# A change to a kernel

A Trainium2 kernel in Tile for eight cores. Each change is traced through the code before it is run; then its result is given, and at the end why.

## The inputs

From the reference program:

~~~python
D_MODEL = 1024
BATCH = 1
SEQ = 512
DEPTH = 1
DEC_BATCH = 1
DEC_SEQ = 1024
PAST_LEN = 128
MIX_WIDTH = D_MODEL
FNET_WIDTH = MIX_WIDTH // 2
FNET_GROUPS = 4
FNET_GROUP_DIM = FNET_WIDTH // FNET_GROUPS
HGRN_WIDTH = MIX_WIDTH - FNET_WIDTH
HGRN_HEADS = 4
HGRN_DK = 128
HGRN_DV = HGRN_WIDTH // HGRN_HEADS
QK_WIDTH = HGRN_HEADS * HGRN_DK
V_WIDTH = HGRN_HEADS * HGRN_DV
IN_WIDTH = FNET_WIDTH + 3 * QK_WIDTH + 2 * V_WIDTH
CHUNK = 64
N_EXPERTS = 16
EC_CAPACITY_FACTOR = 2
D_FF_EXPERT = 2 * D_MODEL
RMS_EPS = 1e-6
kernel_name = "fnet_hgrn2_expert_choice_hybrid_encoder"
_drawn_inputs = setup_float32
def setup_float32(seed: int = 0) -> dict:
    key = jax.random.key(0)
    ks = jax.random.split(key, 15)
    f32 = jnp.float32
    def dense(k, shape, fan_in):
        return jax.random.normal(k, shape, f32) * fan_in ** -0.5
    def gain(k, shape):
        return 1.0 + 0.02 * jax.random.normal(k, shape, f32)
    return {
        "x_prompt": jax.random.normal(ks[0], (BATCH, SEQ, D_MODEL), f32),
        "x_sample": jax.random.normal(ks[1], (DEC_BATCH, DEC_SEQ, D_MODEL), f32),
        "norm_mix": gain(ks[2], (DEPTH, D_MODEL)),
        "w_in": dense(ks[3], (DEPTH, D_MODEL, IN_WIDTH), D_MODEL),
        "w_fnet": dense(ks[4], (DEPTH, FNET_GROUPS, FNET_GROUP_DIM, FNET_GROUP_DIM), FNET_GROUP_DIM),
        "lb_fwd": 1.0 + 0.1 * jax.random.normal(ks[5], (DEPTH, QK_WIDTH), f32),
        "lb_bwd": 1.0 + 0.1 * jax.random.normal(ks[6], (DEPTH, QK_WIDTH), f32),
        "hgrn_out_norm": gain(ks[7], (DEPTH, HGRN_DV)),
        "w_out": dense(ks[8], (DEPTH, MIX_WIDTH, D_MODEL), MIX_WIDTH),
        "norm_ffn": gain(ks[9], (DEPTH, D_MODEL)),
        "w_router": dense(ks[10], (DEPTH, D_MODEL, N_EXPERTS), D_MODEL),
        "w_gate": dense(ks[11], (DEPTH, N_EXPERTS, D_MODEL, D_FF_EXPERT), D_MODEL),
        "w_up": dense(ks[12], (DEPTH, N_EXPERTS, D_MODEL, D_FF_EXPERT), D_MODEL),
        "w_down": dense(ks[13], (DEPTH, N_EXPERTS, D_FF_EXPERT, D_MODEL), D_FF_EXPERT),
        "norm_final": gain(ks[14], (D_MODEL,)),
    }
def setup_float32(seed=0):
    import zlib
    import numpy as np
    out = dict(_drawn_inputs(seed))
    spreads = {}
    factors = {'norm_mix': 3.246, 'hgrn_out_norm': 5.335, 'norm_ffn': 3.715, 'norm_final': 2.872}
    for name, (base, spread) in spreads.items():
        noise = np.random.default_rng([zlib.crc32(name.encode()), seed]).standard_normal(out[name].shape)
        drawn = base * np.exp(spread * noise) if base else spread * noise
        out[name] = __import__('jax').numpy.asarray(drawn.astype(out[name].dtype))
    for name, factor in factors.items():
        out[name] = (out[name] * factor).astype(out[name].dtype)
    return out
def setup_inputs():
    return {k: jnp.asarray(v).astype(jnp.bfloat16) for k, v in setup_float32(0).items()}
~~~

## The kernel

This version passes the check below. Parts that the changes do not touch are left out, as marked.

~~~python
import numpy as np
import concourse.bass as bass
import concourse.tile as tile
from concourse import mybir
from concourse.kernels.custom_comms.mesh import tile_mesh_allgather_device, tile_mesh_alltoall_device
F32 = mybir.dt.float32
F16 = mybir.dt.float16
BF16 = mybir.dt.bfloat16
ACT = mybir.ActivationFunctionType
ALU = mybir.AluOpType
AX = mybir.AxisListType
GROUPS = [list(range(8))]
D, KT = 1024, 8
NS, NP = 512, 256
NT = NS + NP
NCH = 6
DBG = None
def input_shard_spec():
    return {
        "x_prompt": (None, "hbm", None),
        "x_sample": (None, "hbm", None),
        "w_gate": (None, ("core_a", "core_b", "hbm"), None, None),
        "w_up": (None, ("core_a", "core_b", "hbm"), None, None),
        "w_down": (None, ("core_a", "core_b", "hbm"), None, None),
    }
def _tables():
# ... lines 27 to 31 left out
    masks = [((s >> (l + 1)) == (t >> (l + 1))) & (((s >> l) & 1) != ((t >> l) & 1)) for l in range(7)]
    masks.append(s == t)
    masks = np.stack(masks, 1).astype(np.float64).reshape(128, 1024)
    tri = (s < t).astype(np.float64)
# ... lines 36 to 39 left out
    def dft(n, rows):
        a = 2 * np.pi * (np.outer(np.arange(n), np.arange(n)) % n) / n
        m = np.stack([np.cos(a), -np.sin(a)], 1)
        return m.reshape(2, rows, 128, 2, n).transpose(0, 2, 1, 3, 4).reshape(2, 128, rows * 2 * n).astype(np.float16)
# ... lines 44 to 47 left out
def kernel(tc, ins, outs):
    nc = tc.nc
    v_, s_, g_, te, sy = nc.vector, nc.scalar, nc.gpsimd, nc.tensor, nc.sync
    def dbg(name, ap):
        if DBG is not None:
            t = nc.dram_tensor("dbg_" + name, list(ap.shape), ap.dtype, kind="Internal")
            sy.dma_start(out=t[:], in_=ap)
            DBG.append("dbg_" + name)
    c16_np, dftS_np, dftP_np, per_np, id32_np = _tables()
    c16_d = nc.inline_tensor(c16_np, "c16")
# ... lines 58 to 68 left out
    with es:
        cp = es.enter_context(tc.tile_pool(name="const", bufs=1))
        wp = es.enter_context(tc.tile_pool(name="w", bufs=8))
        ps = es.enter_context(tc.tile_pool(name="ps", bufs=2, space=bass.MemoryType.PSUM))
        def mm(shape, dt=F32):
            return ps.tile(shape, dt, name="mm", tag="mm", bufs=2)
        def tp(shape, dt=F16):
            return ps.tile(shape, dt, name="tp", tag="tp", bufs=2)
        def acc(shape, dt=F32):
            return ps.tile(shape, dt, name="acc", tag="acc", bufs=1)
        c16 = cp.tile([128, c16_np.shape[1]], F16, name="c16")
# ... lines 80 to 83 left out
        id32 = cp.tile([128, 128], F32, name="id32")
        eps = cp.tile([128, 1], F32, name="eps")
        v_.memset(eps[:], 1e-6)
        per = cp.tile([128, 2], F32, name="per")
        m01 = per[:, 0:2]
        nmv = cp.tile([128, 2, KT], BF16, name="nmv")
        nmf = cp.tile([128, 2, KT], F32, name="nmf")
        on_ = cp.tile([128, 1], BF16, name="on_")
        mo = cp.tile([128, 2], F32, name="mo")
        wr = cp.tile([128, KT, 16], BF16, name="wr")
        wrn = cp.tile([128, KT, 16], F16, name="wrn")
        nlb = cp.tile([128, D], BF16, name="nlb")
        x1s = cp.tile([128, D], F16, name="x1s")
        x1p = cp.tile([128, D], F16, name="x1p")
        def wtile(pool=None):
            return wp.tile([128, 4096], BF16, name="w", tag="w") if pool is None else pool.tile([128, 4096], BF16, name="w2", tag="w2")
        W = {}
        def keep_busy(n, pool=None):
            p = (pool or tp)([128, 512], F32)
            for _ in range(n):
                te.matmul(p[:], lhsT=ident, rhs=c16[:, 0:512], start=True, stop=True)
        def rsqrt(out, ms, P):
            s_.activation(out=out, in_=ms, func=ACT.Sqrt, bias=eps[0:P, 0:1])
            v_.reciprocal(out=out, in_=out)
        dmy = cp.tile([128, 8], F32, name="dmy")
        def warm(i, func, src):
            s_.activation(out=dmy[:, i:i + 1], in_=src, func=func, scale=0.0, bias=eps[:, 0:1])
        def load_w(e, which, q, pool=None):
            src = ins[which][0, e]
            t = wtile(pool)
            if which == "w_down":
                v = t[:].rearrange("p (k d) -> p k d", k=4)
                sap = src[q * 512:(q + 1) * 512, :].rearrange("(k p) d -> p k d", p=128)
            else:
                v = t[:].rearrange("p (k f) -> p k f", k=8)
                sap = src[:, q * 512:(q + 1) * 512].rearrange("(k p) f -> p k f", p=128)
            W[(e, which, q)] = v
            sy.dma_start(out=v, in_=sap)
        mix = ExitStack()
        mp = mix.enter_context(tc.tile_pool(name="mix", bufs=1))
        early = ExitStack()
        ep = early.enter_context(tc.tile_pool(name="early", bufs=1))
        xt = [ep.tile([128, D], BF16, name=f"x{i}") for i in range(6)]
        wsec = [ep.tile([128, KT, 128], BF16, name=f"ws{i}") for i in range(4)]
        wvg = ep.tile([128, KT, 256], BF16, name="wvg")
        wsrc = ins["w_in"][0].rearrange("(k p) (s c) -> p k s c", p=128, c=512)
        def load_x(i):
            sy.dma_start(out=xt[i][:], in_=ins["x_sample"][0, i * 128:(i + 1) * 128, :] if i < 4 else ins["x_prompt"][0, (i - 4) * 128:(i - 3) * 128, :])
        def load_sec(q, dst, eng):
            eng.dma_start(out=dst, in_=wsrc[:, :, q, bass.ds(hh * 128, 128)])
        wf = mp.tile([128, 128], BF16, name="wf")
        xos = mp.tile([128, D], BF16, name="xos")
        xop = mp.tile([128, D], BF16, name="xop")
# ... lines 137 to 169 left out
        for q in range(2):
            t = wtile()[:].rearrange("p (k d) -> p k d", k=4)
            sy.dma_start(out=t, in_=ins["w_out"][0, q * 512:(q + 1) * 512, :].rearrange("(k p) d -> p k d", p=128))
            wo.append(t)
        sy.dma_start(out=nlb[:], in_=ins["norm_final"][:].rearrange("(o d) -> o d", o=1).partition_broadcast(128))
        load_w(0, "w_gate", 0)
        sp_order.close()
        E_ = mybir.EngineType
        man = ExitStack()
        man.enter_context(tc.manual_schedule(engines={E_.DVE, E_.Activation, E_.PE, E_.Pool}))
        warm(0, ACT.Sigmoid, eps[:, 0:1])
        cold = cp.tile([128, 512], F16, name="cold")
        v_.memset(cold[:], 0.0)
        mhalf = cp.tile([128, 4], F32, name="mhalf")
        v_.memset(mhalf[:], -0.5)
        A5 = mp.tile([128, NCH, 128], F16, name="A5")
        A6 = mp.tile([128, NCH, 128], F16, name="A6")
        g_.memset(A5[:], 0.0)
        g_.memset(A6[:], 0.0)
        pc = mm([128, 512])
        def warm_pe(n):
            for _ in range(n):
                te.matmul(pc[:], lhsT=cold[:, 0:128], rhs=cold[:], start=True, stop=True)
        warm_pe(6)
        identb = cp.tile([128, 128], BF16, name="identb")
        v_.tensor_copy(out=identb[:], in_=ident)
        v_.tensor_copy(out=nmf[:, 0, :], in_=nmv[:, 0, :])
        ss = ep.tile([128, 6], F32, name="ss")
        rs = ep.tile([128, 6], F32, name="rs")
        rsB = ep.tile([128, NT], F32, name="rsB")
        xT = ep.tile([128, KT, NT], F16, name="xT")
        def square(i, on_act):
            junk = ep.tile([128, D], BF16, name="junk", tag="junk", bufs=2)
            if on_act:
                s_.activation(out=junk[:], in_=xt[i][:], func=ACT.Square, scale=1.0 / 32, accum_out=ss[:, i:i + 1])
            else:
                v_.scalar_tensor_tensor(out=junk[:], in0=xt[i][:], scalar=1.0 / D, in1=xt[i][:], op0=ALU.mult, op1=ALU.mult, accum_out=ss[:, i:i + 1])
        def x_in(i):
            pt = (tp, tp, acc, mm, tp, tp)[i]([128, KT, 128], BF16)
            for k in range(KT):
                te.transpose(pt[:, k, :], xt[i][:, k * 128:(k + 1) * 128], identb[:])
            return pt
        def x_out(i, pt, on_act):
            (s_.copy if on_act else v_.tensor_copy)(out=xT[:, :, i * 128:(i + 1) * 128], in_=pt[:])
        def fold(w):
            g_.tensor_tensor(out=w.bitcast(F16), in0=w, in1=nmf[:, 0, :].rearrange("p (k o) -> p k o", o=1).to_broadcast([128, KT, 128]), op=ALU.mult)
        def spread(a, b):
            p = acc([128, b - a, 128], F32)
            for i in range(a, b):
                te.matmul(p[:, i - a, :], lhsT=rs[:, i:i + 1].to_broadcast([128, 128]), rhs=id32[:], start=True, stop=True)
            s_.copy(out=rsB[:, a * 128:b * 128], in_=p[:].rearrange("p a b -> p (a b)"))
        def inv_rms(a, b):
            g_.tensor_scalar(out=rs[:, a:b], in0=ss[:, a:b], scalar1=1e-6, scalar2=None, op0=ALU.add)
            g_.tensor_tensor(out=rs[:, a:b], in0=rs[:, a:b], in1=mhalf[:, 0:b - a], op=ALU.pow)
        square(0, True)
        pt0 = x_in(0)
# ... lines 226 to 246 left out
        mark = cp.tile([1, 64], F32, name="mark")
        @contextmanager
        def sp_after(ap, hops=1):
            for h in range(hops):
                src = ap if h == 0 else mark[0:1, 16 * (h - 1):16 * h].bitcast(ap.dtype)[:, 0:ap.shape[1]]
                ins_ = sy.dma_start(out=mark[0:1, 16 * h:16 * (h + 1)].bitcast(ap.dtype)[:, 0:ap.shape[1]], in_=src)
            with tc.issue_after(ins_.ins):
                yield
        def proj_part(p, sec, a, b, k0=0, k1=KT):
            for k in range(k0, k1):
                te.matmul(p[:, a:b], lhsT=wsec[sec][:].bitcast(F16)[:, k, :], rhs=xT[:, k, a:b], start=(k == 0), stop=(k == KT - 1))
        def proj_T(sec):
            p = mm([128, NT])
            proj_part(p, sec, 0, 512)
            proj_part(p, sec, 512, 768)
            return p
        def scaled(p):
            z = ep.tile([128, NT], F32, name="z", tag="z", bufs=2)
            for a, b in ((0, 512), (512, 768)):
                v_.tensor_tensor(out=z[:, a:b], in0=p[:, a:b], in1=rsB[:, a:b], op=ALU.mult)
            return z
        ff = mp.tile([128, NT], F32, name="ff")
        fb = mp.tile([128, NT], F32, name="fb")
        KR = mp.tile([128, NT], F16, name="KR")
        KP = mp.tile([128, NT], F16, name="KP")
        QP = mp.tile([128, NT], F16, name="QP")
        QR = mp.tile([128, NT], F16, name="QR")
        q16 = mp.tile([128, NT], F16, name="q16")
        kd = mp.tile([128, NT], F16, name="kd")
        uT = mp.tile([128, NT], F16, name="uT")
        vt = mp.tile([128, NCH, 128], F16, name="vt")
        gate = mp.tile([128, NCH, 128], F32, name="gate")
        sg = mp.tile([128, NT], F32, name="sg")
        pre = mp.tile([128, 2, NCH], F32, name="pre")
        CW = mp.tile([128, 256], F16, name="CW")
        ab = mp.tile([128, NCH, 256], F16, name="ab")
        sendF = mp.tile([128, 8, 192], F16, name="sendF")
        recvX = mp.tile([128, 8, 512], F16, name="recvX")
        recvF = mp.tile([128, 8, 192], F16, name="recvF")
        recvS = mp.tile([128, 8, 128], F16, name="recvS")
        recvP = mp.tile([128, 8, 64], F16, name="recvP")
        affS = cp.tile([128, 8, 17], F32, name="affS")
        affP = cp.tile([128, 8, 17], F32, name="affP")
        h2d = nc.dram_tensor("h2d", [1536, D], F16, kind="Internal")
# ... lines 291 to 293 left out
        def vg(c0, n):
            p = (mm if n == 4 else tp)([128, n, 256], F32)
            for c in range(n):
                for k in range(KT):
                    te.matmul(p[:, c, :], lhsT=xT[:, k, (c0 + c) * 128:(c0 + c + 1) * 128], rhs=wvg[:].bitcast(F16)[:, k, :], start=(k == 0), stop=(k == KT - 1))
            return p
        def vt_out(p, c0, cs):
            for c in cs:
                s_.activation(out=vt[:, c0 + c, :], in_=p[:, c, 0:128], func=ACT.Copy, scale=rs[:, c0 + c:c0 + c + 1])
        def gate_sig(p, c0, cs):
            for c in cs:
                s_.activation(out=gate[:, c0 + c, :], in_=p[:, c, 128:256], func=ACT.Sigmoid, scale=rs[:, c0 + c:c0 + c + 1])
        def vg_act(p, c0, cs):
            vt_out(p, c0, cs)
            gate_sig(p, c0, cs)
        def vg_mul(p, c0, cs):
            for c in cs:
                v_.scalar_tensor_tensor(out=gate[:, c0 + c, :], in0=p[:, c, 128:256], scalar=rs[:, c0 + c:c0 + c + 1], in1=gate[:, c0 + c, :], op0=ALU.mult, op1=ALU.mult)
        def f_ab(c0):
            p = tp([128, 2, 256], F32)
            for c in range(2):
                te.matmul(p[:, c, :], lhsT=uT[:, (c0 + c) * 128:(c0 + c + 1) * 128], rhs=CW[:], start=True, stop=True)
            def out():
                for c in range(2):
                    s_.activation(out=ab[:, c0 + c, :], in_=p[:, c, :], func=ACT.Copy, scale=rs[:, c0 + c:c0 + c + 1])
            return out
        fill, post = [], []
        def f_evac():
            while post:
                post.pop(0)()
        def f_fill(n):
            for _ in range(min(n, len(fill))):
                fill.pop(0)()
        def f_dft(b):
            hold = {}
            steps = [(kt, cs) for kt in range(4 if b < 2 else 2) for cs in range(2)]
            def one(i, kt, cs):
                if i == 0:
                    hold["p"] = tp([128, 512], F32)
                p = hold["p"]
                rhs = (dS, dS2)[kt // 2][:, kt % 2, cs, b * 512:(b + 1) * 512] if b < 2 else dP[:, kt, cs, :]
                te.matmul(p[:], lhsT=ab[:, kt + (4 if b == 2 else 0), cs * 128:(cs + 1) * 128], rhs=rhs, start=(i == 0), stop=(i == len(steps) - 1))
                if i == len(steps) - 1:
                    post.append(lambda: evac(p))
            def evac(p):
                if True:
                    if b < 2:
                        s_.activation(out=sF[:, :, b, 0:128], in_=p[:].rearrange("p (h n) -> p h n", h=4), func=ACT.Copy, scale=float(1024 ** -0.5))
                    else:
                        for j in range(2):
                            s_.activation(out=sF[:, :, j, 128:192], in_=p[:, j * 256:(j + 1) * 256].rearrange("p (h n) -> p h n", h=4), func=ACT.Copy, scale=float(512 ** -0.5))
            for i, (kt, cs) in enumerate(steps):
                fill.append(lambda i=i, kt=kt, cs=cs: one(i, kt, cs))
        TFs, TBs, Kxs = [ff], [fb], []
        def vw(t, m):
            return t[:].rearrange("p (b s m) -> p b s m", s=2, m=m)
        def upd(t, side, T, m, eng):
            nb = NT // (2 * m)
            o = vw(t, m)[:, :, side, :]
            Tv = T[:].rearrange("p (b s) -> p b s", s=2)
            eng.tensor_tensor(out=o, in0=o, in1=Tv[:, :, 1 - side:2 - side].to_broadcast([128, nb, m]), op=ALU.mult)
        def decay(T, nm_, l, eng):
            T2 = mp.tile([128, NT // (2 << l)], F32, name=f"{nm_}{l}")
            Tv = T[l][:].rearrange("p (b s) -> p b s", s=2)
            eng.tensor_tensor(out=T2[:], in0=Tv[:, :, 0], in1=Tv[:, :, 1], op=ALU.mult)
            T.append(T2)
        ccs = ExitStack()
        cc = ccs.enter_context(tc.collective(replica_groups=GROUPS, shared_outs=[recvX[:], recvF[:], recvS[:], recvP[:], affS[:], affP[:], h2dS, h2dP], sems=8, stream="mix"))
        def send(i, dst, src, how, arrive):
            inc = cc.remote_dma_broadcast_einops(dst, src, remote_sem=cc.sems[i], **how)
            return lambda: cc.wait_inc(cc.sems[i], inc, acquire=[arrive])
# ... lines 365 to 381 left out
        for l in range(7):
            Kxs.append(mp.tile([128, NT], F16, name=f"Kx{l}"))
        def kx_f(l):
            s_.copy(out=vw(Kxs[l], 1 << l)[:, :, 0, :], in_=vw(KR, 1 << l)[:, :, 0, :])
        def kx_b(l):
            g_.tensor_copy(out=vw(Kxs[l], 1 << l)[:, :, 1, :], in_=vw(KP, 1 << l)[:, :, 1, :])
        z = scaled(p)
        s_.activation(out=ff[:], in_=z[:], func=ACT.Sigmoid)
# ... lines 390 to 392 left out
        for l in range(2):
            decay(TFs, "TF", l, v_)
        upd(KR, 0, TFs[0], 1, v_)
        kx_f(1)
        for l in range(2, 5):
            decay(TFs, "TF", l, v_)
        z = scaled(p3)
        upd(KR, 0, TFs[1], 2, v_)
        s_.activation(out=fb[:], in_=z[:], func=ACT.Sigmoid)
        s_.activation(out=KP[:], in_=z[:], func=ACT.Sigmoid, scale=-1.0)
        for l in range(5, 7):
            decay(TFs, "TF", l, v_)
        kx_f(2)
        decay(TBs, "TB", 0, v_)
        decay(TBs, "TB", 1, v_)
        pvp = pq = ab0 = ab2 = None
        for l in range(7):
            m = 1 << l
            kx_b(l)
            if l == 0:
                v_.tensor_tensor(out=kd[:], in0=kd[:], in1=KP[:], op=ALU.add)
                s_.copy(out=uT[:], in_=pu[:])
                s_.copy(out=CW[:], in_=p_cw[:])
                ab0 = f_ab(0)
                pq = acc([128, NT])
                proj_part(pq, 1, 0, 512)
                proj_part(pq, 1, 512, 768)
                ab2 = f_ab(2)
            if l >= 2:
                upd(KR, 0, TFs[l], m, v_)
                if l < 6:
                    kx_f(l + 1)
            upd(KP, 1, TBs[l], m, v_)
            if 1 <= l < 6:
                decay(TBs, "TB", l + 1, g_)
            if l == 3:
                vg_act(pvs, 0, (0,))
            if l == 4:
                vg_act(pvs, 0, (1,))
            if l == 5:
                vg_act(pvs, 0, (2, 3))
        z = scaled(pq)
        ab0()
        Kt, pts = [], []
        for d, Ks in ((0, KR), (1, KP)):
            pts.append(tp([128, 1024], F16))
            for c in range(NCH):
                te.transpose(pts[d][:, c * 128:(c + 1) * 128], Ks[:, c * 128:(c + 1) * 128], ident)
            Kt.append(mp.tile([128, NCH, 128], F16, name=f"Kt{d}"))
            if d == 0:
                ab2()
        pvp = vg(4, 2)
        s_.copy(out=Kt[0][:].rearrange("p a b -> p (a b)"), in_=pts[0][:, 0:768])
        v_.tensor_copy(out=Kt[1][:].rearrange("p a b -> p (a b)"), in_=pts[1][:, 0:768])
        s_.activation(out=sg[:], in_=z[:], func=ACT.Sigmoid)
        vg_mul(pvs, 0, (0, 1, 2, 3))
        v_.tensor_tensor(out=q16[:], in0=z[:], in1=sg[:], op=ALU.mult)
        v_.tensor_tensor(out=QP[:], in0=q16[:], in1=ff[:], op=ALU.mult)
        vt_out(pvp, 4, (0, 1))
        for d, (T, order) in enumerate(((TFs[7], orders[0]), (TBs[7], orders[1]))):
            for seq in order:
                g_.tensor_copy(out=pre[:, d, seq[0]:seq[0] + 1], in_=m01[:, 1 - d:2 - d])
                for n, c in list(enumerate(seq))[1:]:
                    g_.tensor_tensor(out=pre[:, d, c:c + 1], in0=pre[:, d, seq[n - 1]:seq[n - 1] + 1], in1=T[:, seq[n - 1]:seq[n - 1] + 1], op=ALU.mult)
        g_.tensor_tensor(out=QR[:], in0=q16[:], in1=fb[:], op=ALU.mult)
        for b in range(3):
            f_dft(b)
        St = {}
        xsend = mp.tile([128, 4, 128], F16, name="xsend")
        Us, first = [], {}
        for d in (1, 0):
            U = mm([128, NCH, 128]) if d == 0 else acc([128, NCH, 128])
            for c in range(NCH):
                te.matmul(U[:, c, :], lhsT=Kt[d][:, c, :], rhs=vt[:, c, :], start=True, stop=True)
            Us.insert(0, U)
        for ti, seq in enumerate(orders[1]):
            first[(1, ti)] = mp.tile([128, 128], F32, name=f"S1{seq[0]}")
            s_.copy(out=first[(1, ti)][:], in_=Us[1][:, seq[0], :])
        U0 = mp.tile([128, NCH, 128], F32, name="U0")
        s_.copy(out=U0[:], in_=Us[0][:])
        Us[0] = U0
        for ti, seq in enumerate(orders[0]):
            first[(0, ti)] = U0[:, seq[0], :]
        gate_sig(pvp, 4, (0, 1))
        warm(2, ACT.Sqrt, eps[:, 0:1])
        def s_chain(d):
            T = (TFs[7], TBs[7])[d]
            for ti, seq in enumerate(orders[d]):
                St[(d, seq[0])] = None
                prev = first[(d, ti)][:] if d else first[(d, ti)]
                for n, c in list(enumerate(seq))[1:]:
                    nxt = xsend[:, d * 2 + ti, :] if n == len(seq) - 1 else mp.tile([128, 128], F32, name=f"S{d}{c}")[:]
                    v_.scalar_tensor_tensor(out=nxt, in0=prev, scalar=T[:, c:c + 1], in1=Us[d][:, c, :], op0=ALU.mult, op1=ALU.add)
                    St[(d, c)] = prev
                    prev = nxt
        early.close()
        kqs = ExitStack()
        kq = kqs.enter_context(tc.tile_pool(name="rank", bufs=1, side="right"))
        md = mix.enter_context(tc.tile_pool(name="mid", bufs=1))
        sendS = md.tile([128, 8, 128], F16, name="sendS")
        sendP = md.tile([128, 8, 64], F16, name="sendP")
        Sin = md.tile([128, 512], F16, name="Sin")
        S16s = {}
        def s_in():
            g_.tensor_copy(out=Sin[:], in_=recvX[:, bass.ds(peer, 1), :].rearrange("p o f -> p (o f)"))
        def s_start(c):
            for d in range(2):
                S16 = S16s[(d, c)] = md.tile([128, 128], F16, name=f"S16{d}{c}")
                si = Sin[:, (d * 2 + c // 4) * 128:(d * 2 + c // 4 + 1) * 128]
                if St[(d, c)] is None:
                    s_.activation(out=S16[:], in_=si, func=ACT.Copy, scale=pre[:, d, c:c + 1])
                else:
                    v_.scalar_tensor_tensor(out=S16[:], in0=si, scalar=pre[:, d, c:c + 1], in1=St[(d, c)], op0=ALU.mult, op1=ALU.add)
        def states():
            for c in range(NCH):
                for d in range(2):
                    te.matmul(oacc[:, c, :], lhsT=(QP, QR)[d][:, c * 128:(c + 1) * 128], rhs=S16s[(d, c)][:], start=False, stop=(d == 1), skip_group_check=True)
        if True:
            def scores(lvl):
                p = mm([128, NCH, 128])
                for side, Q in ((0, QR), (1, QP)):
                    if lvl == 7:
                        if side:
                            for c in range(NCH):
                                te.matmul(p[:, c, :], lhsT=kd[:, c * 128:(c + 1) * 128], rhs=q16[:, c * 128:(c + 1) * 128], start=True, stop=True)
                        continue
                    m = 1 << lvl
                    nb = 64 // m
                    for c in range(NCH):
                        te.matmul(p[:, c, :].rearrange("p (b s m) -> p b s m", s=2, m=m)[:, :, side, :], lhsT=Kxs[lvl][:, c * 128:(c + 1) * 128],
                                  rhs=vw(Q, m)[:, c * nb:(c + 1) * nb, side, :], start=True, stop=True)
                return p
            def evac(p, lvl):
                if lvl in (5, 6):
                    A = (A5, A6)[lvl - 5]
                    m = 1 << lvl
                    for b in range(128 // m):
                        s_.copy(out=A[b * m:(b + 1) * m, :, (b ^ 1) * m:((b ^ 1) + 1) * m], in_=p[b * m:(b + 1) * m, :, (b ^ 1) * m:((b ^ 1) + 1) * m])
                else:
                    A = md.tile([128, NCH, 128], F16, name="A", tag="A", bufs=4)
                    s_.copy(out=A[:], in_=p[:])
                    v_.tensor_tensor(out=A[:], in0=A[:], in1=masks[:, lvl:lvl + 1, :].to_broadcast([128, NCH, 128]), op=ALU.mult)
                return A
            def apply(A, lvl):
                for c in range(NCH):
                    te.matmul(oacc[:, c, :], lhsT=A[:, c, :], rhs=vt[:, c, :], start=(lvl == 7 and c in (0, 4)), stop=False, skip_group_check=True)
            s_chain(1)
            vg_mul(pvp, 4, (0, 1))
            s_chain(0)
            got_x = send(0, recvX[:], xsend[:].rearrange("p a b -> p (a b)"), ALLG, recvX[:])
            p7 = scores(7)
            ab4 = f_ab(4)
            ab4()
            pend = []
            for l in range(7):
                p = scores(l)
                upd(QR, 0, TBs[l], 1 << l, v_ if l > 4 else g_)
                upd(QP, 1, TFs[l], 1 << l, v_)
                if l == 0:
                    pend.append((evac(p7, 7), 7))
                    oacc = acc([128, NCH, 128])
                if l == 5:
                    f_evac()
                pend.append((evac(p, l), l))
                f_evac()
                if l:
                    apply(*pend.pop(0))
                f_fill(1 if l else 4)
                if l == 4:
                    got_x()
                    s_in()
                if l >= 5:
                    for c in range(3 * l - 15, 3 * l - 12):
                        s_start(c)
            apply(*pend.pop(0))
            f_fill(2)
            apply(*pend.pop(0))
            states()
            f_fill(20)
        with sp_after(xsend[0:1, 1, 0:16]):
            load_w(0, "w_up", 0)
            load_w(0, "w_gate", 1)
        g_.tensor_scalar(out=mo[:], in0=m01, scalar1=on_[:, 0:1], scalar2=None, op0=ALU.mult)
        g_.tensor_copy(out=nmf[:, 1, :], in_=nmv[:, 1, :])
        g_.tensor_tensor(out=wrn[:], in0=wr[:], in1=nmf[:, 1, :].rearrange("p (k o) -> p k o", o=1).to_broadcast([128, KT, 16]), op=ALU.mult)
        yF = md.tile([128, 4, 256], F16, name="yF")
        def y_f():
            got_f()
            rv = recvF[:].rearrange("p (h j) f -> p h j f", j=2)
            v_.tensor_tensor(out=yF[:, :, 0:128], in0=rv[:, :, 0, 0:128], in1=rv[:, :, 1, 0:128], op=ALU.add)
            g_.tensor_tensor(out=yF[:, :, 128:192], in0=rv[:, :, 0, 128:192], in1=rv[:, :, 1, 128:192], op=ALU.add)
            g_.tensor_copy(out=yF[:, :, 192:256], in_=yF[:, :, 128:192])
        og = md.tile([128, NCH, 128], F32, name="og")
        oss = md.tile([128, NCH], F32, name="oss")
        y16 = md.tile([128, NCH, 128], F16, name="y16")
        rb = ExitStack()
        dp = rb.enter_context(tc.tile_pool(name="disp", bufs=1, side="right"))
        po = {}
        def norm_gate(part, c0, c1, between=None):
            osq = md.tile([128, c1 - c0, 128], F32, name=f"osq{part}")
            s_.activation(out=osq[:], in_=oacc[:, c0:c1, :], func=ACT.Square, scale=float(128 ** -0.5))
            v_.tensor_reduce(out=oss[:, c0:c1], in_=osq[:], axis=AX.X, op=ALU.add)
            v_.tensor_tensor(out=og[:, c0:c1], in0=oacc[:, c0:c1], in1=gate[:, c0:c1], op=ALU.mult)
            rsqrt(oss[:, c0:c1], oss[:, c0:c1], 128)
            if between:
                between()
            v_.tensor_tensor(out=y16[:, c0:c1], in0=og[:, c0:c1], in1=oss[:, c0:c1].rearrange("p (c o) -> p c o", o=1).to_broadcast([128, c1 - c0, 128]), op=ALU.mult)
        def send_y(part, c0, c1, snd, rcv):
            sv = snd[:].rearrange("p (h j) n -> p h j n", j=2)
            nc2 = (c1 - c0) // 2
            for g in range(2):
                pt = tp([128, nc2, 128])
                for c in range(nc2):
                    te.transpose(pt[:, c, :], y16[:, c0 + g * nc2 + c, :], ident)
                src_ = pt[:].rearrange("p c (a n) -> p (c a) n", n=128 >> part)
                for j in range(2):
                    if g == 0:
                        s_.activation(out=sv[:, 0:2, j, :], in_=src_, func=ACT.Copy, scale=mo[:, j:j + 1])
                    else:
                        v_.tensor_scalar(out=sv[:, 2:4, j, :], in0=src_, scalar1=mo[:, j:j + 1], scalar2=None, op0=ALU.mult)
            return send(2 + part, rcv[:], snd[:], A2A, rcv[:])
        def out_proj(isp, y, w0, first, halves=(0, 1), ns=(0, 1, 2, 3)):
            if isp not in po:
                po[isp] = mm([128, 2, 512])
            for half in halves:
                for n in ns:
                    te.matmul(po[isp][:, half, :], lhsT=y(n), rhs=w0[:, n, half * 512:(half + 1) * 512], start=first and n == 0, stop=not first and n == 3)
        sqh = [dp.tile([128, 2], F32, name=f"sqh{i}") for i in range(2)]
        ex_ = [dp.tile([128, 17], F32, name=f"ex{i}") for i in range(2)]
        sqs = [ex_[i][:, 16:17] for i in range(2)]
        def y_in(isp):
            t = md.tile([128, 4, 128], F16, name=f"yR{isp}")
            rv = (recvS, recvP)[isp][:].rearrange("p (h j) f -> p h j f", j=2)
            w_ = 128 >> isp
            eng = (v_, g_)[isp]
            eng.tensor_tensor(out=t[:, :, 0:w_], in0=rv[:, :, 0, :], in1=rv[:, :, 1, :], op=ALU.add)
            if isp:
                eng.tensor_copy(out=t[:, :, 64:128], in_=t[:, :, 0:64])
            return t
        def residual(isp, half):
            x1, xo = ((x1s, xos), (x1p, xop))[isp]
            hs = slice(half * 512, (half + 1) * 512)
            v_.tensor_tensor(out=x1[:, hs], in0=po[isp][:, half, :], in1=xo[:, hs], op=ALU.add)
        def res_sq(isp, half):
            x1 = (x1s, x1p)[isp]
            junk = dp.tile([128, 512], F16, name="junk2", tag="junk2", bufs=2)
            s_.activation(out=junk[:], in_=x1[:, half * 512:(half + 1) * 512], func=ACT.Square, scale=1.0 / 32, accum_out=sqh[isp][:, half:half + 1])
        def router_in(isp, q, st):
            x1 = (x1s, x1p)[isp]
            st["pt"] = tp([128, 4, 128])
            if q == 0:
                st["hT"] = dp.tile([128, KT, 128], F16, name=f"hT{isp}")
            for k in range(4 * q, 4 * q + 4):
                te.transpose(st["pt"][:, k - 4 * q, :], x1[:, k * 128:(k + 1) * 128], ident)
            if q == 0 or isp == 0:
                v_.tensor_copy(out=st["hT"][:, 4 * q:4 * q + 4, :], in_=st["pt"][:])
            else:
                s_.copy(out=st["hT"][:, 4:8, :], in_=st["pt"][:])
        def router_mm(isp, st):
            lg = tp([128, 16], F32) if isp else acc([128, 16])
            for k in range(KT):
                te.matmul(lg[:], lhsT=st["hT"][:, k, :], rhs=wrn[:, k, :], start=(k == 0), stop=(k == KT - 1))
            return lg
        nt = dp.tile([128, 2], F32, name="nt")
        def router_stat(isp):
            v_.scalar_tensor_tensor(out=nt[:, isp:isp + 1], in0=sqh[isp][:, 0:1], scalar=1e-6, in1=sqh[isp][:, 1:2], op0=ALU.add, op1=ALU.add)
            g_.tensor_tensor(out=sqs[isp], in0=nt[:, isp:isp + 1], in1=mhalf[:, 0:1], op=ALU.pow)
        def router_exp(isp, lg):
            sq = sqs[isp]
            mx = dp.tile([128, 1], F32, name=f"mx{isp}")
            ex = ex_[isp]
            sm = dp.tile([128, 1], F32, name=f"sm{isp}")
            v_.tensor_reduce(out=mx[:], in_=lg[:], axis=AX.X, op=ALU.max, negate=True)
            v_.tensor_tensor(out=mx[:], in0=mx[:], in1=sq, op=ALU.mult)
            s_.activation(out=ex[:, 0:16], in_=lg[:], func=ACT.Exp, bias=mx[:, 0:1], scale=sq, accum_out=sm[:])
            return ex, sm
        def router_out(ex, sm):
            v_.reciprocal(out=sm[:], in_=sm[:])
            v_.tensor_scalar(out=ex[:, 0:16], in0=ex[:, 0:16], scalar1=sm[:, 0:1], scalar2=None, op0=ALU.mult)
            return ex
        col = kq.tile([128, 12, 2], F32, name="col")
        tg = kq.tile([128, 12, 4], F16, name="tg")
        rw = kq.tile([128, 1536], F32, name="rows")
        mj = kq.tile([128, 1024], F16, name="mj")
        def rows(e, q0, n, pool, eng=None):
            p = pool([128, n, 128], F32)
            for q in range(n):
                te.matmul(p[:, q, :], lhsT=col[:, q0 + q, e:e + 1].to_broadcast([128, 128]), rhs=id32[:], start=True, stop=True)
            (v_.tensor_copy if eng else s_.copy)(out=rw[:, q0 * 128:(q0 + n) * 128], in_=p[:].rearrange("p a b -> p (a b)"))
        def compare(e, q0, nq, pool, order, hooks={}):
            end = q0 + nq
            rsum = kq.tile([128, nq], F32, name=f"rsum{e}{q0}")
            cnt = pool([128, nq], F32)
            te.matmul(cnt[:], lhsT=ident, rhs=base[:, q0:end], start=True, stop=False, skip_group_check=True)
            for n, (r, on_act) in enumerate(order):
                w = (end - r) * 128
                M = kq.tile([128, nq * 128], F16, name=f"M{nq}", tag=f"M{nq}", bufs=4)
                if on_act:
                    v_.tensor_scalar(out=M[:, 0:w], in0=rw[:, r * 128:end * 128], scalar1=col[:, r, e:e + 1], scalar2=None, op0=ALU.is_le)
                    s_.activation(out=mj[:, 0:w], in_=M[:, 0:w], func=ACT.Copy, accum_out=rsum[:, r - q0:r - q0 + 1])
                else:
                    v_.tensor_scalar(out=M[:, 0:w], in0=rw[:, r * 128:end * 128], scalar1=col[:, r, e:e + 1], scalar2=None, op0=ALU.is_le, op1=ALU.add, accum_out=rsum[:, r - q0:r - q0 + 1])
                for q in range(r + 1, end):
# ... lines 696 to 699 left out
        ORDER_S = ((7, 0), (0, 1), (6, 0), (1, 1), (2, 1), (5, 0), (3, 1), (4, 0))
# ... lines 701 to 712 left out
        got_p = send_y(1, 4, 6, sendP, recvP)
        warm(3, ACT.Exp, sendP[:, 7, 63:64])
        with sp_after(sendP[0:1, 7, 0:16]):
            load_w(0, "w_up", 1)
# ... lines 717 to 736 left out
        residual(1, 1)
        g_.tensor_copy(out=tg[:, :, 0], in_=tokid)
        got_as()
        g_.tensor_copy(out=col[:, 0:8], in_=affS[:, :, bass.ds(pidg * 2, 2)])
        rows(0, 4, 4, mm)
        rows(0, 0, 4, acc, v_)
        res_sq(1, 0)
        res_sq(1, 1)
        router_stat(1)
        router_in(1, 0, r1)
        router_in(1, 1, r1)
        g_.tensor_copy(out=tg[:, 0:8, 1:3], in_=col[:, 0:8])
        g_.tensor_copy(out=tg[:, 0:8, 3], in_=affS[:, :, 16])
        lg1 = router_mm(1, r1)
        late = []
        def exp_p():
            late.append(router_exp(1, lg1))
        def out_p():
            exP = router_out(*late.pop())
            got = send(7, affP[:], exP[:], ALLG, affP[:])
            late.append(send(6, h2dP.rearrange("(r p) f -> r p f", r=8), x1p[0:64, :], toD, h2dP))
            got()
            for b in range(2):
                pv = affP[b * 64:(b + 1) * 64, :, :].rearrange("p (i b) e -> p i b e", b=2)[:, :, b, :]
                g_.tensor_copy(out=col[b * 64:(b + 1) * 64, 8:12], in_=pv[:, :, bass.ds(pidg * 2, 2)])
        kS0 = compare(0, 0, 8, acc, ORDER_S, {0: exp_p, 1: out_p, 3: lambda: rows(0, 8, 4, tp)})
        kP0 = compare(0, 8, 4, tp, ((8, 0), (9, 1), (10, 0), (11, 0)))
        for b in range(2):
            pv = affP[b * 64:(b + 1) * 64, :, :].rearrange("p (i b) e -> p i b e", b=2)[:, :, b, :]
            g_.tensor_copy(out=tg[b * 64:(b + 1) * 64, 8:12, 3], in_=pv[:, :, 16])
        last = g_.tensor_copy(out=tg[:, 8:12, 1:3], in_=col[:, 8:12])
        for st in ("oS", "oP", "tail"):
            tc.hold_ready_signals(GROUPS, last.ins, stream=st)
        warm(4, ACT.Silu, kP0[1][:, 3:4])
        got_xs()
        late.pop()()
        with sp_after(affP[0:1, 0, 0:16]):
            load_w(0, "w_gate", 2)
# ... lines 775 to 778 left out
        bp = es.enter_context(tc.tile_pool(name="moe", bufs=1))
        dq = kqs.enter_context(tc.tile_pool(name="disp2", bufs=1, side="right"))
        w2s = ExitStack()
        w2 = w2s.enter_context(tc.tile_pool(name="w2", bufs=8, side="right"))
        xe = [dq.tile([128, KT, 192], F16, name=f"xe{e}") for e in range(2)]
        gC = bp.tile([128, 3], F32, name="gC")
        SelT = dq.tile([128, 8, 2, 128], BF16, name="SelT")
        SelpT = dq.tile([128, 4, 128], BF16, name="SelpT")
        ownS = bp.tile([128, 8, 2, 128], BF16, name="ownS")
        ownP = bp.tile([128, 8, 64], BF16, name="ownP")
        he = [bp.tile([128, 16, 192], BF16, name=f"he{e}") for e in range(2)]
        dsp = ExitStack()
        kp = dsp.enter_context(tc.tile_pool(name="topk", bufs=1))
        Sel = kp.tile([128, 2, 8, 128], F16, name="Sel")
        Selp = kp.tile([128, 4, 2, 64], F16, name="Selp")
        def prefix(e, q0, nq, cap, pool, cnt, rsum):
            mask = kp.tile([128, nq], F16, name=f"mask{e}{q0}")
            v_.scalar_tensor_tensor(out=mask[:], in0=cnt[:], scalar=float(cap), in1=rsum[:], op0=ALU.subtract, op1=ALU.is_lt)
            sp = pool([128, nq], F32)
            te.matmul(sp[:], lhsT=tri, rhs=mask[:], start=True, stop=False, skip_group_check=True)
            for off in range(1, nq):
                te.matmul(sp[:, off:nq], lhsT=ones, rhs=mask[:, 0:nq - off], start=False, stop=(off == nq - 1), skip_group_check=True)
            off_ = kp.tile([128, nq], F32, name=f"off{e}{q0}")
            v_.tensor_scalar(out=off_[:], in0=mask[:], scalar1=-1000.0, scalar2=1000.0, op0=ALU.mult, op1=ALU.add)
            return sp, off_
        def slots(e, q0, nq, sp, off_):
            slot = kp.tile([128, nq], F32, name=f"slot{e}{q0}")
            v_.tensor_tensor(out=slot[:], in0=off_[:], in1=sp[:], op=ALU.add)
            return slot
        idx = [kp.tile([128, 2], mybir.dt.int32, name=f"idx{e}") for e in range(2)]
        tab = [kp.tile([128, 2, 4], F32, name=f"tab{e}") for e in range(2)]
        dg = [kp.tile([128, 2, 128], F16, name=f"dg{e}") for e in range(2)]
        xn = [kp.tile([128, D], F16, name="xns"), kp.tile([64, D], F16, name="xnp")]
        def gather_rows(e, g, slot, q0, nq, n, sel, pool):
            p = pool([128, 4], F32)
            for r in range(nq):
                (g_ if e == 0 and g == 0 and r in (5, 7) else v_).tensor_scalar(out=sel(r), in0=iota[:, 0:n], scalar1=slot[:, r:r + 1], scalar2=None, op0=ALU.is_equal)
                te.matmul(p[0:n, :], lhsT=sel(r), rhs=tg[:, q0 + r, :], start=(r == 0), stop=(r == nq - 1))
            v_.tensor_copy(out=idx[e][0:n, g:g + 1], in_=p[0:n, 0:1])
            g_.indirect_dma_start(out=xn[g][:], out_offset=None, in_=h2d[:, :], in_offset=bass.IndirectOffsetOnAxis(ap=idx[e][0:n, g:g + 1], axis=0))
            v_.tensor_copy(out=tab[e][0:n, g, :], in_=p[0:n, :])
            v_.tensor_scalar(out=dg[e][0:n, g, 0:n], in0=ident[0:n, 0:n], scalar1=tab[e][0:n, g, 3:4], scalar2=None, op0=ALU.mult)
            if g == 0:
                v_.tensor_copy(out=gC[:, e:e + 1], in_=tab[e][:, 0, 1 + e:2 + e])
        def nm(k0, k1, n):
            return nmf[:, 1, k0:k1].rearrange("p (k o) -> p k o", o=1).to_broadcast([128, k1 - k0, n])
        def take(e, g, n, a):
            p = mm([128, KT, n]) if g == 0 else tp([128, KT, n], F32)
            for k in range(KT):
                te.matmul(p[:, k, :], lhsT=xn[g][:, k * 128:(k + 1) * 128], rhs=dg[e][0:n, g, 0:n], start=True, stop=True)
            k1 = 4 if g == 0 else 8
            v_.tensor_tensor(out=xe[e][:, 0:k1, a:a + n], in0=p[:, 0:k1], in1=nm(0, k1, n), op=ALU.mult)
            for k in range(k1, KT):
                s_.activation(out=xe[e][:, k, a:a + n], in_=p[:, k], func=ACT.Copy, scale=nmf[:, 1, k:k + 1])
        def select(e, kS=None, kP=None):
            if kS is None:
                rows(e, 4, 4, mm)
                rows(e, 0, 4, mm)
                kS = compare(e, 0, 8, acc, ORDER_S, {3: lambda: rows(e, 8, 4, tp)})
                kP = compare(e, 8, 4, tp, ((8, 1), (10, 0), (9, 0), (11, 0)))
            fS = prefix(e, 0, 8, 128, acc, *kS)
            fP = prefix(e, 8, 4, 64, tp, *kP)
            gather_rows(e, 0, slots(e, 0, 8, *fS), 0, 8, 128, lambda r: Sel[:, e, r, :], acc)
            gather_rows(e, 1, slots(e, 8, 4, *fP), 8, 4, 64, lambda r: Selp[:, r, e, :], tp)
        def back(e):
            pt = tp([128, 8, 128])
            for r in range(8):
                te.transpose(pt[:, r, :], Sel[:, e, r, :], ident)
            s_.copy(out=SelT[:, :, e, :], in_=pt[:])
        def taken(e):
            take(e, 0, 128, 0)
            take(e, 1, 64, 128)
        def gate_up(e, f2):
            p = mm([128, 2, 2, 256])
            for ff2 in range(2):
                f = f2 * 2 + ff2
                for gi, nm_ in enumerate(("w_gate", "w_up")):
                    wt = W[(e, nm_, f // 4)]
                    for k in range(KT):
                        te.matmul(p[:, ff2, gi, 0:192], lhsT=wt[:, k, (f % 4) * 128:(f % 4 + 1) * 128], rhs=xe[e][:, k, :], start=(k == 0), stop=(k == KT - 1))
            sg = dq.tile([128, 2, 192], F32, name="sgm", tag="sgm", bufs=2)
            s_.activation(out=sg[:], in_=p[:, :, 0, 0:192], func=ACT.Silu)
            v_.tensor_tensor(out=he[e][:, f2 * 2:f2 * 2 + 2, :], in0=p[:, :, 1, 0:192], in1=sg[:], op=ALU.mult)
            return sg
# ... lines 863 to 878 left out
        with sp_after(idx[1][0:1, 1:2], 2):
# ... lines 880 to 882 left out
            for e in range(2):
                for q in range(4):
                    load_w(e, "w_down", q)
        gp = acc([128, 4])
        for r in range(4):
            te.matmul(gp[:], lhsT=Selp[:, r].rearrange("p e c -> p (e c)"), rhs=tg[:, 8 + r, :], start=(r == 0), stop=(r == 3))
# ... lines 889 to 893 left out
        v_.tensor_copy(out=SelpT[:], in_=pt[:])
# ... lines 895 to 905 left out
        kqs.close()
        warm(5, ACT.Sqrt, sg[:, 0, 0:1])
        tl = es.enter_context(tc.tile_pool(name="tail", bufs=1, side="right"))
        def wd(e, f):
            return W[(e, "w_down", f // 4)][:, f % 4, :]
        yPT = tl.tile([128, KT, 2, 64], BF16, name="yPT")
        x2 = {64: tl.tile([64, D], F16, name="x2p"), 128: tl.tile([128, D], F16, name="x2s")}
        x2n = {64: tl.tile([64, D], F16, name="x2np"), 128: tl.tile([128, D], F16, name="x2ns")}
        x1_ = {64: x1p[0:64, :], 128: x1s[:]}
        ssq = {64: tl.tile([64, 8], F32, name="ssp"), 128: tl.tile([128, 8], F32, name="sss")}
        cuts = (0, 256, 512, 768, 896, 1024)
        R = {}
        pieces = {(64, n): tl.tile([128, 8, 512], BF16, name=f"rcvp{n}") for n in range(2)}
        pieces.update({(128, n): tl.tile([128, 8, 2 * (cuts[n + 1] - cuts[n])], BF16, name=f"rcvs{n}") for n in range(5)})
        xall = tl.tile([128, 8, D], F16, name="xall")
        rall = tl.tile([128, 8, 1], F32, name="rall")
        falls = [tl.tile([128, 8, 512], BF16, name=f"fall{c}") for c in range(2)]
# ... lines 923 to 932 left out
        def gather(kind, n, src):
            dst = R[(kind, n)]
            inc = fin.remote_dma_broadcast_einops(dst, src, remote_sem=lane[(kind, n)], repeat="R p f -> S p R f")
            return lambda: fin.wait_inc(lane[(kind, n)], inc, acquire=[dst])
        def settle(P, a, b, n):
# ... lines 938 to 940 left out
            for r in range(8):
                if P == 128:
                    for e in range(2):
                        te.matmul(p[:], lhsT=ownS[:, r, e, :], rhs=rcv[:, r, e * w:(e + 1) * w], start=(r == 0 and e == 0), stop=(r == 7 and e == 1))
                else:
                    te.matmul(p[:], lhsT=ownP[:, r, :], rhs=rcv[:, r, :], start=(r == 0), stop=(r == 7))
            v_.tensor_tensor(out=x2[P][:, a:b], in0=x1_[P][:, a:b], in1=p[:], op=ALU.add)
            junk = tl.tile([128, w], F16, name=f"junk{P}_{w}", tag=f"junk{P}_{w}", bufs=1)
            s_.activation(out=junk[0:P, :], in_=x2[P][:, a:b], func=ACT.Square, scale=1.0 / 32, accum_out=ssq[P][:, n:n + 1])
            v_.tensor_tensor(out=x2n[P][:, a:b], in0=x2[P][:, a:b], in1=nlb[0:P, a:b], op=ALU.mult)
        def rstd(P, n):
            sq = tl.tile([P, 1], F32, name=f"fsq{P}")
            v_.tensor_reduce(out=sq[:], in_=ssq[P][:, 0:n], axis=AX.X, op=ALU.add)
            rsqrt(sq[:], sq[:], P)
            return sq
        def finish_p():
            sq = rstd(64, 2)
            fo = tl.tile([64, D], BF16, name="fo")
            got = []
            for c in range(2):
                cs = slice(c * 512, (c + 1) * 512)
                v_.tensor_scalar(out=fo[:, cs], in0=x2n[64][:, cs], scalar1=sq[:, 0:1], scalar2=None, op0=ALU.mult)
                got.append(gather("f", c, fo[:, cs]))
            for g in got:
                g()
            return falls
        def store_p(falls):
            dst = outs[0][0].rearrange("(j h p) d -> p h j d", j=2, h=4)
            for c in range(2):
                fv = falls[c][0:64].rearrange("p (h j) d -> p h j d", j=2)
                for j in range(2):
                    sy.dma_start(out=dst[:, :, j, c * 512:(c + 1) * 512], in_=fv[:, :, j, :])
        def down_s(c, between=None):
            a, b = cuts[c:c + 2]
            w = b - a
            y = tl.tile([128, 2, w], BF16, name=f"y{w}", tag=f"y{w}", bufs=2)
            for e in range(2):
# ... lines 978 to 980 left out
                if e == 0:
                    if between:
                        between()
                    s_.activation(out=y[:, e, :], in_=p[:], func=ACT.Copy, scale=gC[:, e:e + 1])
                else:
                    v_.tensor_scalar(out=y[:, e, :], in0=p[:], scalar1=gC[:, e:e + 1], scalar2=None, op0=ALU.mult)
            yv = y[:].rearrange("p e d -> p (e d)")
            gather(128, c, yv)()
            return y
        def down_p(h, e):
            p = tp([128, 4, 64], F32)
            for k in range(4 * h, 4 * h + 4):
                for f in range(16):
                    te.matmul(p[:, k - 4 * h, :], lhsT=wd(e, f)[:, k * 128:(k + 1) * 128], rhs=he[e][:, f, 128:192], start=(f == 0), stop=(f == 15))
            v_.tensor_copy(out=yPT[:, 4 * h:4 * h + 4, e, :], in_=p[:])
        def send_p(h):
            pt = acc([128, 4, 128], BF16)
            for k in range(4):
                te.transpose(pt[:, k, :], yPT[:, 4 * h + k].rearrange("p e c -> p (e c)"), identb[:])
            y = tl.tile([128, 512], BF16, name="yP", tag="yP", bufs=2)
            s_.activation(out=y[:], in_=pt[:].rearrange("p a b -> p (a b)"), func=ACT.Copy, scale=gC[:, 2:3])
            gather(64, h, y[:])()
        with tc.manual_schedule(engines={E_.DVE, E_.Activation, E_.PE}):
            def settled(c):
                a, b = cuts[c:c + 2]
                settle(128, a, b, c)
                gather("x", c, x2n[128][:, a:b])()
# ... lines 1008 to 1029 left out
            for r in range(8):
                if r % 3 < 2:
                    v_.tensor_scalar(out=fo[:, r, :], in0=xall[:, r, :], scalar1=rall[:, r, 0:1], scalar2=None, op0=ALU.mult)
                else:
                    s_.activation(out=fo[:, r, :], in_=xall[:, r, :], func=ACT.Copy, scale=rall[:, r, 0:1])
                sy.dma_start(out=dst[:, r // 2, r % 2, :], in_=fo[:, r, :])
~~~

## The check

Each version is built for the chip and then run in the instruction-level simulator with its race detector on. The run must end, and the outputs must be finite and agree with the reference within bounds. A version can fail by a data race, a semaphore race, a deadlock, NaN or inf, wrong values, a read of memory that it has not written, or a refusal by the build. The simulator fills memory that was never written with NaN and refuses most reads of bytes that still belong to an earlier tile. Tile gives a tile its slot at its first write; tiles of one tag take their slots in the order in which the code first writes them, while other ready work may be reordered; a deadlock over slots is found when the kernel is built. The race detector takes semaphore waits and drains, with what follows from them, as order. Queue order serves between TensorE's matmuls and transposes, except in the row-tile case below; on another engine it does not order a compute instruction's write after an earlier compute instruction's read, whatever the distance. It also counts as data races, when nothing orders them, two engines on one PSUM bank and 32-partition quadrant, reads included; two matmuls from different row tiles of one tiling mode into one bank and quadrant; and two Pool instructions in which different Q7 cores both read or both write the same 16 partitions, the cores being counted from each operand's start partition. A wait on an engine's compute instruction covers its earlier compute instructions. Most reads of SBUF or PSUM bytes last written under another tensor's name are refused, padding included.

## Change 1, to the kernel above

~~~diff
--- before.py
+++ after.py
@@ -542,7 +542,6 @@
             got_x = send(0, recvX[:], xsend[:].rearrange("p a b -> p (a b)"), ALLG, recvX[:])
             p7 = scores(7)
             ab4 = f_ab(4)
-            ab4()
             pend = []
             for l in range(7):
                 p = scores(l)
@@ -554,6 +553,8 @@
                 if l == 5:
                     f_evac()
                 pend.append((evac(p, l), l))
+                if l == 1:
+                    ab4()
                 f_evac()
                 if l:
                     apply(*pend.pop(0))
~~~

### Trace

1. The diff has two hunks.
   - Hunk 1 removes `ab4()` after `ab4 = f_ab(4)`. That call is two ScalarE activations reading a `tp` PSUM tile and `rs[:, 4:6]`, and writing `ab[:, 4:6, :]`.
   - Hunk 2 puts the same call in the level loop at `l == 1`, after `pend.append((evac(p, l), l))` and before `f_evac()`. No shape, semaphore or index changes.

2. PSUM slots: does a later `tp` tile need the slot that `ab4` still has to read? The latest `tp` tiles in code order are `pts[0]`, `pts[1]`, `pvp` and the `f_ab(4)` tile. With two slots, `pvp` takes that of `pts[0]`, and `f_ab(4)` that of `pts[1]`.
   - At l=0, `f_fill(4)` runs four of the eight steps of `f_dft(0)`; step 0 takes a `tp` tile in the slot of `pvp`. Its last reader is `vg_mul(pvp, 4, (0, 1))`, issued before the loop.
   - Trips l=1 to l=4 add one step each, so the eighth runs at l=4. `f_evac()` at l=5 evacuates it, and `f_fill(1)` at l=5 opens `f_dft(1)`, which takes the `f_ab(4)` slot. The moved call is at l=1, four trips earlier. No cycle here.

3. Consumers of `ab[:, 4:6]`: `f_dft` uses `ab[:, kt + (4 if b == 2 else 0), ...]`. For b=0 and b=1, kt is 0 to 3, so only chunks 0 to 3 are read. Chunks 4 and 5 are read at b=2, whose steps start after 16 fills. The loop runs 4 + 6 = 10 and `f_fill(2)` makes 12, so b=2 lies in `f_fill(20)`. The l=1 write precedes it and Tile tracks the dependency.

4. Banks: the `f_ab(4)` tile is 2 x 256 x 4 = 2048 bytes, one bank. DFT 0 writes the other `tp` bank while ScalarE reads this one, and `mm` and `acc` have their own slots. The two matmuls in the bank both have `start=True`; as the Trainium skill puts it, the first-matmul flag clears written-bits and not data, so chunk 4's values survive.

5. The second input of the moved activation: `scale=rs[:, c0 + c:c0 + c + 1]`. `rs = ep.tile([128, 6], F32, name="rs")` belongs to the pool `early`. `early.close()` comes before the `s_chain` calls, and `md`, the pool `mid`, is then opened on the same side over `mix`. So `mid` takes the space `early` gave up. Who first writes a `mid` tile?

6. Before the change, the code between `early.close()` and the loop writes only `mix` tiles: `s_chain` writes `xsend` and `mp` tiles, `vg_mul` writes `gate`, and `ab4()` writes `ab`. `sendS`, `sendP`, `Sin` and the S16 tiles are only named. The first `mid` write is `s_.copy(out=A[:], in_=p[:])` in `evac(p7, 7)` at l=0. Both late readers of `rs`, `vg_mul(pvp, ...)` and `ab4()`, stood before it.

7. After the change the ScalarE order is: copy for `evac(p7, 7)`, copy for `evac(p, 0)`, copy for `evac(p, 1)`, then the two activations reading `rs`. The block is under `tc.manual_schedule(engines={E_.DVE, E_.Activation, E_.PE, E_.Pool})`, so ScalarE keeps code order. A release depends on all accessors of the tile. If the space of `early` is handed over as a whole, the first copy into `A` waits for the release of `rs`, which waits for `ab4`, behind that copy on the same queue. That is a cycle.

8. Would a byte-level handover avoid it? In printed call order, `xt` takes 6 x 2048 = 12288 bytes, `wsec` 8192 and `wvg` 4096, so `rs` lies near 24.6 KB of `early`. In `mid`, 2048 + 1024 + 1024 bytes precede `A`, whose four buffers are 4 x 1536 = 6144, ending near 10 KB. With that layout `A` would cover `xt`, long finished, and not `rs`. The placement and grain of the release are not printed, so this escape stays open.

9. `masks` multiplies, `apply` and `upd` do not touch `ab` or `rs`. No new operand form appears, so legality is unchanged.

10. Weighing: PSUM slots, DFT data and banks close. The one fault is a read from a closed pool moved behind the first write of the pool that replaces it. A whole-pool release gives a certain cycle at build; a byte-wise release would let the version pass. The forecast is the cycle, with real doubt.

Verdict before the run: it deadlocks (chance of passing: 42 in 100).

### Result

The version deadlocked.

~~~text
concourse.bass_interp.DeadlockException: Deadlock detected!
Tile mm_676 (needed by I-677, InstMatmult from kernel.py::522) is waiting for a slot of tag 'mm' (without tag= or offset=, a tile's tag is its name) of pool 'ps' (bufs=2); all of that tag's slots are held by mm_639, mm_649.
If the tiles on a line above must be live at the same time, raise bufs= for their tag or give some of them another tag.
Core 0, ins I-614, BassTilePoolBoundary (release boundary of pool early) from kernel.py::488 deadlocked waiting for instruction I-694, InstActivation from kernel.py::318 to complete in instruction I-614
Core 0, ins I-614, BassTilePoolBoundary (release boundary of pool early) from kernel.py::488 deadlocked waiting for instruction I-695, InstActivation from kernel.py::318 to complete in instruction I-614
Core 0, ins I-615, BassTilePoolBoundary (alloc boundary of pool rank) from kernel.py::490 deadlocked waiting for instruction I-614, BassTilePoolBoundary (release boundary of pool early) from kernel.py::488 to complete in instruction I-615
Core 0, ins I-618, BassTilePoolBoundary (alloc boundary of pool mid) from kernel.py::491 deadlocked waiting for instruction I-614, BassTilePoolBoundary (release boundary of pool early) from kernel.py::488 to complete in instruction I-618
Core 0, ins I-665, InstTensorCopy from kernel.py::533 deadlocked waiting for instruction I-618, BassTilePoolBoundary (alloc boundary of pool mid) from kernel.py::491 to complete in instruction I-665
Core 0, ins I-666, InstTensorTensor from kernel.py::534 deadlocked waiting for instruction I-665, InstTensorCopy from kernel.py::533 to complete in instruction I-666
Core 0, ins I-666, InstTensorTensor from kernel.py::534 deadlocked waiting for instruction I-618, BassTilePoolBoundary (alloc boundary of pool mid) from kernel.py::491 to complete in instruction I-666
[cut]
~~~

## Trying a fix

Step 7 found this. I-694 and I-695 are the moved `ab4()` activations reading `rs`; they hold release boundary I-614 of `early`, hence boundary I-618 of `mid` and first copy I-665 into `A`, ahead of them on ScalarE. `rs` has to outlive `early`, so it moves to `mix`.

~~~diff
--- before.py
+++ after.py
@@ -196,5 +196,5 @@
         v_.tensor_copy(out=nmf[:, 0, :], in_=nmv[:, 0, :])
         ss = ep.tile([128, 6], F32, name="ss")
-        rs = ep.tile([128, 6], F32, name="rs")
+        rs = mp.tile([128, 6], F32, name="rs")
         rsB = ep.tile([128, NT], F32, name="rsB")
         xT = ep.tile([128, KT, NT], F16, name="xT")
~~~

With `rs` in `mix`, the moved `ab4()` touches only `mix` and PSUM, so `early` no longer waits for it and the wait of `mm_676` for a slot goes too. The printed uses need no change. The cost is one small padded tile that stays through `mid`; the space total is not printed, which leaves a slight risk. The `tp` slots and readers of `ab` hold by steps 2 and 3. A pass is likely. Chance of passing: 91 in 100.

The patched version passed the check.

The run confirms that keeping `rs` in `mix` lets the call stay at `l == 1`; the patched version was not run on a chip. The patch cures the fault: the read no longer belongs to a closed pool, and no order is added. It costs 24 bytes per partition of `mix`, before padding, held after `early` closes. The printed code shows no other reader of an `early` tile behind the first write to `mid`.

## Why change 1 failed

The deciding rule comes from the message's boundary lines: by default, the first write of a pool that takes over the space of a closed one waits for every user of the closed pool. ScalarE keeps code order under `tc.manual_schedule`, so such a user may not stand behind that write on its queue. Before the change the lines were protected because `ab4()` stood before the loop, ahead of the first write to `mid`.

On a chip. The build stops while the instructions are being ordered, so no program exists and nothing reaches a chip.

The trace in hindsight. The forecast was right. Steps 5 to 7 decided it, naming `rs`, the pools, the copy into `A` and the ScalarE order.

Step 6 has one false phrase: before the loop the code "writes only `mix` tiles". `p7 = scores(7)` and `f_ab(4)` also write PSUM tiles of `ps`; the finding is unaffected, since none of these is a `mid` tile.

Step 8 left open an escape that rested on placement and the grain of the release. The message closes it: the pool is handed over as a whole, so where `A` lies relative to `rs` does not matter. Step 10's doubt falls with it.

The slot, fill and bank counts of steps 2 to 4 recount correctly.

To carry over. When an instruction is moved later under a manual schedule, list the pool of every operand. If one of those pools was closed and a pool opened after it waits for its release, check that the moved instruction does not come after a first write to that later pool, whether by the order of its own queue or through dependencies over other engines.
